# Draining the half-done second-group transform of the hidden input before the first feed-forward weights are prepared at the end of attention

A Trainium2 kernel in Tile, reviewed for correctness before it was run.

## The reference

~~~python
import jax, jax.numpy as jnp
from jax import lax
import numpy as np
D_MODEL = 1024
BATCH = 1
SEQ = 2048
DEPTH = 1
N_HEADS_ATTN = 8
HEAD_DIM = 64
ATTN_WIDTH = N_HEADS_ATTN * HEAD_DIM
IDX_HEADS = 8
IDX_DIM = 32
TOPK_MAX = 256
Q_BLOCK = 128
CONV_WIDTH = D_MODEL - ATTN_WIDTH
CONV_GROUPS = 8
CONV_K = 3
MIX_WIDTH = ATTN_WIDTH + CONV_WIDTH
ROPE_THETA = 500000.0
ROPE_DIM = HEAD_DIM // 4
D_FF = ((-(-8 * D_MODEL // 3)) + 255) // 256 * 256
DEEPNORM_ALPHA = (2.0 * DEPTH) ** 0.25
DEEPNORM_BETA = (8.0 * DEPTH) ** -0.25
EPS = 1e-5
NEG_INF = -1e30
IN_SPLITS = (ATTN_WIDTH, HEAD_DIM, HEAD_DIM, IDX_HEADS * IDX_DIM, IDX_DIM, IDX_HEADS,
             CONV_WIDTH, CONV_WIDTH, CONV_WIDTH)
IN_COLS = sum(IN_SPLITS)
kernel_name = "hymba_dsa_shortconv_deepnorm_adaln"
def rope_tables(seq_len):
    pos = jnp.arange(seq_len, dtype=jnp.float32)
    inv = ROPE_THETA ** (-(jnp.arange(0, ROPE_DIM, 2, dtype=jnp.float32) / ROPE_DIM))
    ang = pos[:, None] * inv[None, :]
    return jnp.cos(ang)[:, None, :], jnp.sin(ang)[:, None, :]
def partial_rope(x, cos, sin):
    cos = cos.astype(x.dtype)
    sin = sin.astype(x.dtype)
    half = ROPE_DIM // 2
    x1, x2, rest = x[..., :half], x[..., half:ROPE_DIM], x[..., ROPE_DIM:]
    return jnp.concatenate([x1 * cos - x2 * sin, x2 * cos + x1 * sin, rest], axis=-1)
def layer_norm(x, g, b):
    xf = x.astype(jnp.float32)
    mu = jnp.mean(xf, axis=-1, keepdims=True)
    var = jnp.mean(jnp.square(xf - mu), axis=-1, keepdims=True)
    y = (xf - mu) * lax.rsqrt(var + EPS) * g.astype(jnp.float32) + b.astype(jnp.float32)
    return y.astype(x.dtype)
def group_rms_norm(x, g, n_groups):
    bsz, s, w = x.shape
    xf = x.astype(jnp.float32).reshape(bsz, s, n_groups, w // n_groups)
    xf = xf * lax.rsqrt(jnp.mean(jnp.square(xf), axis=-1, keepdims=True) + EPS)
    return (xf.reshape(bsz, s, w) * g.astype(jnp.float32)).astype(x.dtype)
def modulate(x, shift, scale):
    return x * (1.0 + scale[:, None, :]) + shift[:, None, :]
def sparse_indexer_attention(q, k, v, qi, ki, wi, k_sel):
    bsz, s, h, dh = q.shape
    n_blk = s // Q_BLOCK
    attn_scale = HEAD_DIM ** -0.5
    key_pos = jnp.arange(s)
    ki32 = ki.astype(jnp.float32)
    def to_blocks(a):
        return jnp.moveaxis(a.reshape((bsz, n_blk, Q_BLOCK) + a.shape[2:]), 1, 0)
    def block_fn(args):
        q_b, qi_b, w_b, t_b = args
        rel = jax.nn.relu(jnp.einsum('bqhd,bsd->bqhs', qi_b.astype(jnp.float32), ki32))
        score = jnp.einsum('bqhs,bqh->bqs', rel, w_b.astype(jnp.float32))
        causal = key_pos[None, :] <= t_b[:, None]
        score = jnp.where(causal[None], score, NEG_INF)
        _, sel = lax.top_k(score, k_sel)
        valid = sel <= t_b[None, :, None]
        kg = jax.vmap(lambda kb, ib: kb[ib])(k, sel)
        vg = jax.vmap(lambda vb, ib: vb[ib])(v, sel)
        logits = jnp.einsum('bqhd,bqkd->bhqk', q_b, kg).astype(jnp.float32) * attn_scale
        logits = jnp.where(valid[:, None], logits, NEG_INF)
        p = jax.nn.softmax(logits, axis=-1).astype(v.dtype)
        return jnp.einsum('bhqk,bqkd->bqhd', p, vg)
    t_blocks = key_pos.reshape(n_blk, Q_BLOCK)
    out = lax.map(block_fn, (to_blocks(q), to_blocks(qi), to_blocks(wi), t_blocks))
    return jnp.moveaxis(out, 0, 1).reshape(bsz, s, h, dh)
def token_mixer(h, w_in, conv_w, attn_norm_g, conv_norm_g, w_out, cos, sin):
    bsz, s, _ = h.shape
    k_sel = min(TOPK_MAX, s // 4)
    proj = h @ w_in
    offsets = np.cumsum(IN_SPLITS)[:-1].tolist()
    q, k, v, qi, ki, wi, gate_b, gate_c, hc = jnp.split(proj, offsets, axis=-1)
    q = partial_rope(q.reshape(bsz, s, N_HEADS_ATTN, HEAD_DIM), cos, sin)
    k = partial_rope(k[:, :, None, :], cos, sin)[:, :, 0, :]
    qi = partial_rope(qi.reshape(bsz, s, IDX_HEADS, IDX_DIM), cos, sin)
    ki = partial_rope(ki[:, :, None, :], cos, sin)[:, :, 0, :]
    wi = wi * (IDX_HEADS ** -0.5 * IDX_DIM ** -0.5)
    attn = sparse_indexer_attention(q, k, v, qi, ki, wi, k_sel).reshape(bsz, s, ATTN_WIDTH)
    attn = group_rms_norm(attn, attn_norm_g, N_HEADS_ATTN)
    u = gate_c * hc
    u_pad = jnp.pad(u, ((0, 0), (CONV_K - 1, 0), (0, 0)))
    conv = sum(conv_w[j] * u_pad[:, j:j + s, :] for j in range(CONV_K))
    conv_out = group_rms_norm(gate_b * conv, conv_norm_g, CONV_GROUPS)
    mixed = jnp.concatenate([attn, conv_out], axis=-1)
    return mixed @ w_out
def swiglu(h, w_gate, w_up, w_down):
    return (jax.nn.silu(h @ w_gate) * (h @ w_up)) @ w_down
def setup_inputs(seed: int = 0) -> dict:
    key = jax.random.key(seed)
    ks = jax.random.split(key, 17)
    n = jax.random.normal
    f32 = jnp.float32
    L = DEPTH
    return {
        "x": n(ks[0], (BATCH, SEQ, D_MODEL), f32),
        "c": n(ks[1], (BATCH, D_MODEL), f32),
        "w_ada": n(ks[2], (L, D_MODEL, 6 * D_MODEL), f32) * (D_MODEL ** -0.5),
        "b_ada": n(ks[3], (L, 6 * D_MODEL), f32) * 0.02,
        "w_in": n(ks[4], (L, D_MODEL, IN_COLS), f32) * (D_MODEL ** -0.5),
        "conv_w": n(ks[5], (L, CONV_K, CONV_WIDTH), f32) * (CONV_K ** -0.5),
        "attn_norm_g": 1.0 + 0.1 * n(ks[6], (L, ATTN_WIDTH), f32),
        "conv_norm_g": 1.0 + 0.1 * n(ks[7], (L, CONV_WIDTH), f32),
        "w_out": n(ks[8], (L, MIX_WIDTH, D_MODEL), f32) * (MIX_WIDTH ** -0.5) * DEEPNORM_BETA,
        "ln1_g": 1.0 + 0.1 * n(ks[9], (L, D_MODEL), f32),
        "ln1_b": 0.02 * n(ks[10], (L, D_MODEL), f32),
        "w_gate": n(ks[11], (L, D_MODEL, D_FF), f32) * (D_MODEL ** -0.5),
        "w_up": n(ks[12], (L, D_MODEL, D_FF), f32) * (D_MODEL ** -0.5),
        "w_down": n(ks[13], (L, D_FF, D_MODEL), f32) * (D_FF ** -0.5) * DEEPNORM_BETA,
        "ln2_g": 1.0 + 0.1 * n(ks[14], (L, D_MODEL), f32),
        "ln2_b": 0.02 * n(ks[15], (L, D_MODEL), f32),
    }
def reference(x, c, w_ada, b_ada, w_in, conv_w, attn_norm_g, conv_norm_g, w_out,
              ln1_g, ln1_b, w_gate, w_up, w_down, ln2_g, ln2_b):
    s = x.shape[1]
    cos, sin = rope_tables(s)
    c_act = jax.nn.silu(c)
    for l in range(DEPTH):
        mod = c_act @ w_ada[l] + b_ada[l]
        sh1, sc1, g1, sh2, sc2, g2 = jnp.split(mod, 6, axis=-1)
        mix = token_mixer(modulate(x, sh1, sc1), w_in[l], conv_w[l], attn_norm_g[l],
                          conv_norm_g[l], w_out[l], cos, sin)
        x = layer_norm(DEEPNORM_ALPHA * x + g1[:, None, :] * mix, ln1_g[l], ln1_b[l])
        ff = swiglu(modulate(x, sh2, sc2), w_gate[l], w_up[l], w_down[l])
        x = layer_norm(DEEPNORM_ALPHA * x + g2[:, None, :] * ff, ln2_g[l], ln2_b[l])
    return x
_drawn_inputs = setup_inputs
def setup_inputs(seed=0):
    import zlib
    import numpy as np
    out = dict(_drawn_inputs(seed))
    spreads = {}
    factors = {'conv_norm_g': 2.842, 'ln1_b': 2.831, 'ln2_b': 2.878, 'attn_norm_g': 2.959}
    for name, (base, spread) in spreads.items():
        noise = np.random.default_rng([zlib.crc32(name.encode()), seed]).standard_normal(out[name].shape)
        drawn = base * np.exp(spread * noise) if base else spread * noise
        out[name] = __import__('jax').numpy.asarray(drawn.astype(out[name].dtype))
    for name, factor in factors.items():
        out[name] = (out[name] * factor).astype(out[name].dtype)
    return out
~~~

## The kernel before

This version deadlocked:

~~~text
DeadlockException: Deadlock detected!
Tile wg0_10_17185 (needed by I-17186, InstDMACopy from kernel.py::989) is waiting for a slot of tag 'fr' of pool 'fe' (bufs=6); all of that tag's slots are held by hr1000_17071, hr1001_17075, hr1010_17073, hr1011_17077, wg0_00_17181, wu0_00_17183.
If the tiles on a line above must be live at the same time, raise bufs= for their tag or give some of them another tag.
  line 1454, in kernel: with tile.TileContext(nc, schedule_with_timeline_sim=True) as tc:
~~~

Parts that the change does not touch are left out, as marked.

~~~python
import math
from contextlib import ExitStack
from itertools import chain
from statistics import NormalDist
import numpy as np
import concourse.bass as bass
import concourse.tile as tile
from concourse import mybir
from concourse._compat import with_exitstack
F32 = mybir.dt.float32
F16 = mybir.dt.float16
BF16 = mybir.dt.bfloat16
I32 = mybir.dt.int32
AF = mybir.ActivationFunctionType
ALU = mybir.AluOpType
AX = mybir.AxisListType
PSUM = bass.MemoryType.PSUM
DRAM = bass.MemoryType.DRAM
P = 128
D = 1024
S = 2048
NB = S // P
KT = D // P
NCH = 4
CH = 512
H = 8
DH = 64
IH = 8
ID = 32
TOPK = 256
DFF = 2816
NF = DFF // P
NP = NF // 2
G1N = 424
ALPHA = 2.0 ** 0.25
EPS = 1e-5
NEG = -1e30
WS = 64.0
SS2 = 2.0 ** 80
WI_SCALE = float(np.float32(IH ** -0.5 * ID ** -0.5)) * SS2
FIRST, MOREX = 7, 9
XB, BB = 5, 3
RAW0, XR, WRB = 8, 3, 3
HNEXT = 3
PULL = 20
TGT = 252.0
NITER = 8
CLIP = 0.04
PROBE = 2
DVE_SHARE = 0.42
GROUPS = [(2, 3, 4, 5), (6, 7, 8), (9, 10)]
LATE = [(11, 12, 13), (14, 15)]
ORDER = [2, 4, 7, 0, 10, 1, 9, 3, 8, 5, 6, 11, 13, 12, 15, 14]
EARLY_ATT = (3, 3, 0)
KEEP, LAG, LB, MB, PB, EARLY, MXP = 3, 2, 2, 4, 5, 1, 400
MIXR = [0, 1, 2, 3]
TAIL = 10
FILL = [4, 2]
HM = (1, 2, 6, 5, 7, 3, 4)
H1V = (7, 5, 6)
H1G = (1, 3, 2)
LASTG = [(10, 1)]
C_ID = 0
C_BLK = 128
C_MASK = 256
C_ROPE_C = 384
C_ROPE_S = C_ROPE_C + NB * 16
C_Z = C_ROPE_S + NB * 16
C_SL = C_Z + NB
C_N = C_SL + NB
C_EXP = C_N + NB
C_IOTA = C_EXP + NB
C_DELTA = C_IOTA + 8
C_END = C_DELTA + 8
# ... lines 75 to 103 left out
def rsqrt(V, pool, dst, src, eps):
    n = dst.shape[1]
    v = pool.tile([P, n], F32, tag=f"rv{n}", name="rv", bufs=2)
    y = pool.tile([P, n], F32, tag=f"ry{n}", name="ry", bufs=2)
    a = pool.tile([P, n], F32, tag=f"rw{n}", name="rw", bufs=2)
    i = pool.tile([P, n], I32, tag=f"ri{n}", name="ri", bufs=2)
# ... lines 110 to 118 left out
def body(ctx: ExitStack, tc: tile.TileContext, A, out, force=False):
    nc = tc.nc
    V, S_, G, T = nc.vector, nc.scalar, nc.gpsimd, nc.tensor
    dma = nc.sync.dma_start
    def dram(name, shape, dt):
        pool = ctx.enter_context(tc.tile_pool(name="d_" + name, bufs=1, space=DRAM))
        return pool.tile(shape, dt, name=name)
# ... lines 126 to 135 left out
    cp = ctx.enter_context(tc.tile_pool(name="cp", bufs=1))
    attn = ctx.enter_context(ExitStack())
    kp = attn.enter_context(tc.tile_pool(name="kp", bufs=1))
    ct = kp.tile([P, C_END], F32, name="ct")
    ident = ct[:, C_ID:C_ID + P]
    ident16 = cp.tile([P, P], F16, name="ident16")
    ones = cp.tile([P, P], F32, name="ones")
    G.memset(ones, 1.0)
    epst = cp.tile([P, 1], F32, name="epst")
    G.memset(epst, EPS)
    epsw = cp.tile([P, 1], F32, name="epsw")
    G.memset(epsw, EPS * WS * WS)
    pp = cp.tile([P, 92], F32, name="pp")
# ... lines 149 to 151 left out
    sc2e = cp.tile([P, KT], F32, name="sc2e")
    sh2e = cp.tile([P, KT], F32, name="sh2e")
    g_d = [dram(f"g_d{i}", [P, D], F32) for i in range(2)]
    k1T = kp.tile([P, S], F16, name="k1T")
    k2T = kp.tile([72, S], F16, name="k2T")
    vst = kp.tile([P, NB, 129], F16, name="vst")
    flag = kp.tile([P, NB], F32, name="flag")
    hpa = attn.enter_context(tc.tile_pool(reuse_waits="tile", name="hpa", bufs=1))
    sa = kp.tile([P, KT], F32, name="sa")
    sb = kp.tile([P, KT], F32, name="sb")
    front = ExitStack()
    hp = front.enter_context(tc.tile_pool(reuse_waits="tile", name="hp", bufs=1))
    psf = front.enter_context(tc.tile_pool(reuse_waits="tile", name="psf", bufs=1, space=PSUM))
    scoring = ExitStack()
    psx = scoring.enter_context(tc.tile_pool(reuse_waits="tile", name="psx", bufs=1, space=PSUM, side="right"))
    ca = cp.tile([P, KT], F32, name="ca")
    def bank():
        return psf.tile([P, CH], F32, tag="b", name="b", bufs=BB)
    def tbank():
        return psf.tile([P, 1024], F16, tag="b", name="tb", bufs=BB)
    p1 = ExitStack()
    wp = p1.enter_context(tc.tile_pool(name="wp", bufs=1))
    start = ExitStack()
    rp0 = start.enter_context(tc.tile_pool(name="rp0", bufs=1, side="right"))
    def raw(n, name):
        return rp0.tile([P, n], F32, tag="raw", name=name, bufs=RAW0)
# ... lines 178 to 180 left out
    w1h = wp.tile([P, KT, G1N], F16, name="w1h")
    w1l = wp.tile([P, KT, G1N], F16, name="w1l")
# ... lines 183 to 187 left out
    th = wp.tile([P, KT], F32, name="th")
# ... lines 189 to 193 left out
    def ada_acc(j, q):
        acc = rp0.tile([P, 2 * P], F32, tag="ada", name=f"ada{j}{q}", bufs=2)
        cs = slice(j * D + q * 2 * P, j * D + (q + 1) * 2 * P)
        for h in range(2):
            w = rp0.tile([P, 4, 2 * P], F32, tag="wa", name=f"wa{j}{q}_{h}", bufs=8)
# ... lines 199 to 206 left out
    def ada_col(ps, acc, j, k0, n, dst, plus):
        for k in range(n):
            T.matmul(ps[:, k:k + 1], acc[:, k * P:(k + 1) * P], ones[:, 0:1], start=True, stop=True)
        V.scalar_tensor_tensor(dst, ps[:, 0:n], plus, b_ada[:, j * KT + k0:j * KT + k0 + n], op0=ALU.add, op1=ALU.add)
    def ada_rest():
        for j in (3, 4, 2, 5):
            for hh in range(2):
                cs = slice(j * D + hh * CH, j * D + (hh + 1) * CH)
                acc = vp.tile([P, CH], F32, tag="ada", name=f"ada{j}{hh}", bufs=1)
                for kt in range(KT):
                    w = vp.tile([P, CH], F32, tag="cr", name="wa", bufs=3)
# ... lines 218 to 228 left out
                else:
                    bb = vp.tile([P, CH], F32, tag="cr", name=f"adab{j}{hh}", bufs=3)
                    dma(bb, A["b_ada"][0:1, cs].broadcast_to([P, CH]))
                    T.matmul(ps, ones, acc, start=True, stop=True)
                    V.tensor_tensor(bb, ps, bb, op=ALU.add)
                    dma(g_d[j == 5][:, hh * CH:(hh + 1) * CH], bb)
                yield
    mod1 = [wp.tile([P, 2, 2], F32, name=f"mod1{q}") for q in range(4)]
# ... lines 237 to 242 left out
    def new_h(c):
        return [(hpa if c < 2 else hp).tile([P, KT, CH], F16, tag=f"{x}{c}", name=f"{x}{c}", bufs=1) for x in ("hi", "lo")]
    def make_h(c):
        hi, lo = new_h(c)
        for k in range(KT):
            r = wp.tile([P, CH], F32, tag="xr", name=f"xr{c}_{k}", bufs=XR)
# ... lines 249 to 253 left out
    i1 = kp.tile([P, P], BF16, name="i1")
    i4 = i1.unsqueeze(1).broadcast_to([P, 4, P])
    u01 = kp.tile([P, P], BF16, name="u01")
    hts = [new_h(0), new_h(1)]
    first = {b: bank() if b < BB else psx.tile([P, CH], F32, tag="x", name=f"first{b}", bufs=XB) for b in range(FIRST)}
    def take_mod(q):
        pa = psx.tile([P, CH], F32, tag="x", name=f"pa{q}", bufs=XB)
# ... lines 261 to 297 left out
    tk = tks.enter_context(tc.tile_pool(name="tk", bufs=1, side="right", reuse_waits="tile"))
    tb_ = scoring.enter_context(tc.tile_pool(name="tb_", bufs=1, side="right", reuse_waits="tile"))
    tie = tb_.tile([P, S], F16, name="tie")
    dma(tie, A["ties"])
    kiT = tb_.tile([P, S], F16, name="kiT")
    wis = tb_.tile([P, NB, IH], F32, name="wis")
    def rope(E, pool, t16, nh, b):
        cosb = ct[:, C_ROPE_C + b * 16:C_ROPE_C + (b + 1) * 16].unsqueeze(1).broadcast_to([P, nh, 16])
        sinb = ct[:, C_ROPE_S + b * 16:C_ROPE_S + (b + 1) * 16].unsqueeze(1).broadcast_to([P, nh, 16])
        ra = pool.tile([P, 10, 16], F32, tag="ra", name="ra", bufs=2)[:, 0:nh]
        rb = pool.tile([P, 10, 16], F32, tag="rb", name="rb", bufs=2)[:, 0:nh]
# ... lines 309 to 312 left out
    def proj1(b):
# ... lines 314 to 320 left out
        t1 = wp.tile([P, G1N], F32, tag="t1", name=f"t1_{b}", bufs=2)
        S_.activation(t1, ps[:, 0:G1N], AF.Copy, scale=1.0 / WS)
        R = t1[:, 0:320].rearrange("p (h d) -> p h d", d=32)
        rope(V, wp, R[:, :, 0:16], 10, b)
        V.tensor_scalar(wis[:, b], t1[:, 416:424], WI_SCALE, None, op0=ALU.mult)
        ks = wp.tile([P, 328], F16, tag="ks", name=f"ks{b}", bufs=2)
# ... lines 327 to 348 left out
        qs = wp.tile([P, IH, 4, ID], F16, tag="qs", name=f"qs{b}", bufs=2)
# ... lines 350 to 354 left out
    def put_qT(pool, qs, dst, name):
# ... lines 356 to 358 left out
        qT = pool.tile([P, IH, P], F16, tag="qT", name=name, bufs=1)
        S_.activation(qT.rearrange("p h t -> p (h t)"), tq, AF.Copy)
        dma(dst, qT)
    def projq(b, hi, lo):
# ... lines 363 to 365 left out
        t2 = qp.tile([P, H, DH], F32, tag="t2", name=f"t2_{b}", bufs=2)
        S_.activation(t2, ps.rearrange("p (h d) -> p h d", d=DH), AF.Copy, scale=1.0 / WS)
        rope(V, qp, t2[:, :, 0:16], 8, b)
        qs = qp.tile([P, H, 2, DH], F16, tag="qs", name=f"qq{b}", bufs=2)
# ... lines 370 to 373 left out
    def get_qT(b):
        qT = tb_.tile([P, IH, P], F16, tag="qTr", name=f"qTr{b}", bufs=2)
        dma(qT.rearrange("p h t -> p (h t)"), qi_d[b])
        return qT
    def relu_of(b, h, k0, n, qT, tag, bufs):
        r = tb_.tile([P, 1024], F32, tag=tag, name=tag, bufs=bufs)
        for i in range(0, n, CH):
            ps = psx.tile([P, CH], F32, tag="x", name="xs", bufs=XB)
            e = min(CH, n - i)
            T.matmul(ps[:, 0:e], qT[:, h], kiT[:, k0 + i:k0 + i + e], start=True, stop=True)
            S_.activation(r[:, i:i + e], ps[:, 0:e], AF.Relu)
        return r
# ... lines 386 to 391 left out
    def topk(blocks, scs):
        nb = len(blocks)
        b0 = blocks[0]
        def sm(name, k=1):
            return tk.tile([P, k, nb], F32, tag=f"{name}", name=f"{name}{b0}", bufs=2)
        def cst(c):
            return ct[:, c + b0:c + b0 + nb]
        st6 = tk.tile([P, nb, 6], F32, tag="st6", name=f"st6_{b0}")
        mv = tk.tile([P, nb, 2], F32, tag="mv", name=f"mv_{b0}")
        for i in range(nb):
            m = 2 * TOPK if blocks[i] >= 4 else TOPK
            head = tk.tile([P, 2 * TOPK], F32, tag="sp", name="head")[:, 0:m]
# ... lines 404 to 412 left out
        ends = tk.tile([P, 2, 2, nb], F32, tag="ends", name=f"ends{b0}", bufs=2)
# ... lines 414 to 434 left out
        for it in range(NITER):
            for i, b in enumerate(blocks):
                n = (b + 1) * P
                n1 = n - n2
                j1 = tk.tile([P, 1024], BF16, tag="j1", name="j1", bufs=1)
                j2 = tk.tile([P, 1216], BF16, tag="j2", name="j2", bufs=1)
# ... lines 441 to 476 left out
        r, thr, m8 = sm("rk")[:, 0], sm("thr")[:, 0], tk.tile([P, nb, 8], F32, tag="m8", name=f"m8{b0}")
        ri = tk.tile([P, nb], I32, tag="ri_", name=f"ri{b0}")
        V.tensor_scalar(ri, hi[:, 1], n2 / 2.0 + 0.25, None, op0=ALU.add)
        V.tensor_scalar(r, ri, -1.0, float(TOPK), op0=ALU.mult, op1=ALU.add)
        for i, b in enumerate(blocks):
            n = (b + 1) * P
            sp = tk.tile([P, S], F32, tag="sp", name="sp", bufs=1)
# ... lines 484 to 487 left out
            pick = tk.tile([P, 8], F32, tag="pick", name="pick")
# ... lines 489 to 491 left out
            u = tk.tile([P, S], BF16, tag="u", name="u", bufs=1)
# ... lines 493 to 499 left out
    def scores():
# ... lines 501 to 510 left out
        def search():
            while searches:
                try:
                    next(searches[0])
                    return True
                except StopIteration:
                    searches.pop(0)
            return False
        while ready[0] < 2:
            yield
        ahead(0)
        cur = -1
        for i, (gi, b, k0, n) in enumerate(parts):
            if gi != cur and gi < early:
                cur = gi
                while len(searches) > 1:
                    search()
                    yield
                big_t = tb_.tile([P, sum(x + 1 for x in groups[gi]) * P], F32, tag=f"sc{gi % 2}", name=f"sc{gi}")
                col = 0
                scs = []
            if k0 == 0:
# ... lines 533 to 536 left out
                else:
                    sc = tb_.tile([P, S], F32, tag="scl", name=f"scl{b}", bufs=1)[:, 0:(b + 1) * P]
            while i + 1 < len(parts) and ready[0] < parts[i + 1][1]:
                yield
            ahead(i + 1)
# ... lines 542 to 544 left out
            if k0 + n == (b + 1) * P:
# ... lines 546 to 548 left out
                if gi < early and b == groups[gi][-1]:
                    searches.append(topk(groups[gi], scs))
        while search():
            yield
    settled = set()
    def late_topk(pool):
        for blocks in LATE:
            big_t = pool.tile([P, max(sum(x + 1 for x in g) for g in LATE) * P], F32, tag="scb", name=f"scb{blocks[0]}")
# ... lines 557 to 565 left out
    stream = scores()
    alive = [True]
    def pull(n):
        for _ in range(n):
            if alive[0]:
                try:
                    with tc.high_priority(offset=0):
                        next(stream)
                except StopIteration:
                    alive[0] = False
    G.memset(vst[:, :, 128:129], 1.0)
    G.memset(flag, 0.0)
    def run_jobs(jobs, done=None):
        live = []
        for i, j in enumerate(jobs + [None] * 4):
            for g in ([j] if j is not None else []) + live[:]:
                try:
                    next(g)
                    if g is j:
                        live.append(g)
# ... lines 586 to 592 left out
    wqp = p4.enter_context(tc.tile_pool(name="wqp", bufs=1, side="right", reuse_waits="tile"))
    wqh = wqp.tile([P, KT, 512], F16, name="wqh")
    wql = wqp.tile([P, KT, 512], F16, name="wql")
    def load_wq():
        for k in range(KT):
            r = wp.tile([P, CH], F32, tag="xr", name=f"wqr{k}", bufs=XR)
            dma(r, A["w1"][k * P:(k + 1) * P, G1N:936])
            split_w(wqh[:, k], wql[:, k], r)
    for b in range(FIRST, MOREX):
        if b == 8:
            hts.append(make_h(2))
        first[b] = psx.tile([P, CH], F32, tag="x", name=f"first{b}", bufs=XB)
# ... lines 605 to 612 left out
    wca = p2.enter_context(tc.tile_pool(name="wca", bufs=1, reuse_waits="tile"))
    def load_wc(t, pool, raw_):
        a = pool.tile([P, KT, 384], F16, tag="wch", name=f"wch{t}")
        b = pool.tile([P, KT, 384], F16, tag="wcl", name=f"wcl{t}")
# ... lines 617 to 622 left out
    qp = p3.enter_context(tc.tile_pool(name="qp", reuse_waits="tile", bufs=1))
    wcs = []
    for i in run_jobs([projq(b, *hts[b // 4]) for b in range(NB)]):
        if i == 4:
            wcs.append(load_wc(0, wca, lambda: qp.tile([P, CH], F32, tag="qr", name="qr", bufs=3)))
    p3.close()
    p4.close()
    vp = p2.enter_context(tc.tile_pool(name="vp", reuse_waits="tile", bufs=1))
    halo = vp.tile([P, 4, 2], F32, name="halo")
    G.memset(halo, 0.0)
    def cv(name, dt=F32, n=CH):
        return vp.tile([P, n], dt, tag=name, name=name, bufs=2)
    def conv(c, t, hi, lo, wh, wl):
# ... lines 636 to 660 left out
        pv = bank()
        T.matmul(pv, ct[:, C_BLK:C_BLK + P], g, start=True, stop=True)
        S_.activation(g, pv, AF.Ln, bias=epst)
        S_.activation(g, g, AF.Exp, scale=-0.5)
        V.tensor_tensor(y, y, g, op=ALU.mult)
        m = vp.tile([P, 4, 2, P], F16, tag="m", name="m", bufs=2)
# ... lines 667 to 670 left out
    class Ring:
        def __init__(self, tag, shape, dt):
            self.tag, self.shape, self.dt, self.slots, self.i = tag, shape, dt, [], 0
        def add(self, pool, n):
            self.i = len(self.slots)
            self.slots += [(pool, n)] * n
        def drop(self, pool):
            self.slots = [x for x in self.slots if x[0] is not pool]
            self.i = 0
        def __call__(self, name):
            pool, n = self.slots[self.i % len(self.slots)]
            self.i += 1
            return pool.tile(self.shape, self.dt, tag=self.tag, name=name, bufs=n)
    def root(pool, dst, src, scale, eps):
        n = dst.shape[1]
        v, y, a = (pool.tile([P, n], F32, tag=f"r{x}{n}", name=f"r{x}", bufs=2) for x in "vyw")
        if eps is None:
            S_.activation(a, src, AF.Ln, scale=scale)
        else:
            S_.activation(a, src, AF.Ln, scale=scale, bias=epsw)
        S_.activation(y, a, AF.Exp, scale=-0.5)
        V.tensor_scalar(v, src, -0.5 * scale, -0.5 * (eps or 0.0), op0=ALU.mult, op1=ALU.add)
        V.tensor_tensor(a, y, y, op=ALU.mult)
        V.tensor_tensor(a, a, v, op=ALU.mult)
        V.scalar_tensor_tensor(dst, a, 1.5, y, op0=ALU.add, op1=ALU.mult)
    wo = [], []
    mixed = set()
    def out_weights(pool):
        for x, tag in ((0, "hi"), (1, "lo")):
            for i in range(2):
                wo[x].append(hpa.tile([P, 4, D], F16, tag=f"{tag}{i}", name=f"wo{tag}{i}", bufs=1))
        g1b = pool.tile([P, D], F32, name="g1b")
        dma(g1b, g_d[0])
        V.tensor_tensor(sa, ln1g, sc2e, op=ALU.mult)
        V.tensor_tensor(sb, ln1b, sc2e, op=ALU.mult)
        V.tensor_tensor(sb, sb, sh2e, op=ALU.add)
        for k in range(KT):
            for hh in range(2):
                ns = slice(hh * CH, (hh + 1) * CH)
                r = pool.tile([P, CH], F32, tag="wr", name="wr", bufs=WRB)
                dma(r, A["w_out"][k * P:(k + 1) * P, ns])
                V.scalar_tensor_tensor(r, r, nrmg[:, k:k + 1], g1b[:, ns], op0=ALU.mult, op1=ALU.mult)
                split_w(wo[0][k // 4][:, k % 4, ns], wo[1][k // 4][:, k % 4, ns], r)
            yield
    def attention(pool=None, background=None, at_block=None, at_end=None):
        keep, lag, pb_, look, two, three = (1, 0, 1, 0, 1, 1) if pool is None else (KEEP, LAG, PB, 2, 2, 3)
        at, aw = ExitStack(), ExitStack()
        aq, sp = [None], [pool]
        qsts, q2s, uas = Ring("qst", [P, H, P], F16), Ring("q2", [72, H, P], F16), Ring("ua", [P, S], BF16)
        if pool is not None:
            for r in (qsts, q2s, uas):
                r.add(pool, 2)
        def open_aq():
            aq[0] = aw.enter_context(tc.tile_pool(name="aq", reuse_waits="tile", bufs=1))
# ... lines 725 to 727 left out
        psm = at.enter_context(tc.tile_pool(name="psm", reuse_waits="tile", bufs=1, space=PSUM, side="right"))
        def mbank():
            return psm.tile([P, CH], F32, tag="m", name="m", bufs=MB)
# ... lines 731 to 744 left out
        def maxima(b, qst, q2, u):
            n_all = (b + 1) * P
            nck = (n_all + 511) // 512
            mp = sp[0].tile([P, H, 4], F32, tag="mp", name=f"mp{b}", bufs=2)
            for h in range(H):
                for j in range(nck):
                    w = min(512, n_all - j * 512)
                    ps = mbank()
                    T.matmul(ps[:, 0:w], qst[:, h], k1T[:, j * 512:j * 512 + w], start=True, stop=True)
                    jk = sp[0].tile([P, CH], BF16, tag="jk", name="jk", bufs=1)
                    V.tensor_tensor_reduce(jk[:, 0:w], ps[:, 0:w], u[:, j * 512:j * 512 + w], scale=1.0, scalar=-3e38,
                                           op0=ALU.add, op1=ALU.max, accum_out=mp[:, h, j:j + 1])
                    yield
            mx = sp[0].tile([P, 72], F32, tag="mx", name=f"mx{b}", bufs=2)
# ... lines 759 to 765 left out
            pc = sp[0].tile([P, P], F32, tag="pc", name=f"pc{b}", bufs=1)
# ... lines 767 to 770 left out
        def weigh(b, kt, qst, q2, u):
            ksl = slice(kt * P, (kt + 1) * P)
            parts = []
            for g in range(2):
                hs = slice(g * 4, g * 4 + 4)
                pl_ = psa.tile([P, CH], F32, tag="l", name="l", bufs=LB)
                T.matmul(pl_, k1T[:, ksl], qst[:, hs], start=True, stop=False)
                T.matmul(pl_, u[:, ksl], i4, start=False, stop=False)
                T.matmul(pl_, k2T[:, ksl], q2[:, hs], start=False, stop=True)
                p32 = aq[0].tile([P, CH], F32, tag="p32", name="p32", bufs=pb_)
                ph = aq[0].tile([P, CH], F16, tag="ph", name="ph", bufs=2 * lag + 2)
                pr = aq[0].tile([P, CH], F16, tag="pr", name="pr", bufs=2 * lag + 2)
# ... lines 783 to 788 left out
        def values(b, kt, po, *parts):
            for h in range(H):
# ... lines 791 to 793 left out
                lhs = ph[:, hh * P:(hh + 1) * P]
                T.matmul(o, lhs, vst[:, kt, 64:129], start=kt == 0 and hh == 0, stop=False)
                T.matmul(o[:, 0:64], lhs, vst[:, kt, 0:64], start=False, stop=False)
                T.matmul(o, pr[:, hh * P:(hh + 1) * P], vst[:, kt, 64:129], start=False, stop=kt == b and hh == 3)
        def finish(b, po):
            ov = aq[0].tile([P, 2, 4, 65], F32, tag="ov", name=f"ov{b}", bufs=two)
            S_.activation(ov, po[:, :, 0:260].rearrange("p g (h d) -> p g h d", d=65), AF.Copy)
            o3 = ov.rearrange("p g h d -> p (g h) d")
            sq = aq[0].tile([P, H, DH], F32, tag="asq", name=f"asq{b}", bufs=1)
            V.tensor_tensor(sq, o3[:, :, 0:64], o3[:, :, 0:64], op=ALU.mult)
            ms = ap.tile([P, 2, H], F32, tag="ms", name=f"ms{b}", bufs=2)
# ... lines 805 to 808 left out
            on = ap.tile([P, H, DH], F32, tag="on", name=f"on{b}", bufs=three)
            V.tensor_tensor(on, o3[:, :, 0:64], ms[:, 0].unsqueeze(2).broadcast_to([P, H, DH]), op=ALU.mult)
            return on
        def mix(b, on, x, mc):
# ... lines 813 to 816 left out
            ah = ap.tile([P, 4, P], F16, tag="ah", name=f"ah{b}", bufs=two)
            al = ap.tile([P, 4, P], F16, tag="al", name=f"al{b}", bufs=two)
# ... lines 819 to 822 left out
            z = ap.tile([P, D], F32, tag="z", name=f"z{b}", bufs=1)
            st = ap.tile([P, 2, 6], F32, tag="st", name=f"st{b}", bufs=2)
# ... lines 825 to 838 left out
            mv = ap.tile([P, 2], F32, tag="mv", name=f"mvl{b}", bufs=2)
            V.bn_aggr(mv, st.rearrange("p a b -> p (a b)"))
            rs = ap.tile([P, 1], F32, tag="rs", name=f"rs{b}", bufs=2)
# ... lines 842 to 846 left out
            h2 = ap.tile([P, KT, P], F32, tag="h2", name=f"h2_{b}", bufs=1)
# ... lines 848 to 859 left out
        MIXN = 15
# ... lines 861 to 863 left out
        def advance(job, n):
            while n > 0 and job[0] is not None:
                try:
                    next(job[0])
                    n -= 1
                    job[1] -= 1
# ... lines 870 to 873 left out
        def peak(p):
            if p < NB:
                b = ORDER[p]
                while background is not None and any(b in g for g in LATE) and b not in settled:
                    next(background)
                held[p] = loads(b)
                peaks[p] = [maxima(b, *held[p]), H * ((b + 4) // 4) + 1]
# ... lines 881 to 888 left out
        ap = at.enter_context(tc.tile_pool(name="ap", reuse_waits="tile", bufs=1))
        psa = at.enter_context(tc.tile_pool(name="psa", reuse_waits="tile", bufs=1, space=PSUM))
# ... lines 891 to 897 left out
        for i in range(len(steps) + lag):
            if i < len(steps):
                p, b, kt = steps[i]
                left = b - kt
                if kt == 0:
                    while mixes and mixes[0][2] <= p - keep:
                        advance(mixes.pop(0), 999)
                    if look or p:
# ... lines 906 to 909 left out
                    mc = ap.tile([P, 4, 2, P], F16, tag="mc", name=f"mc{b}", bufs=keep)
                    dma(mc, m_d[b // 4][:, b % 4])
                    x = ap.tile([P, D], F32, tag="x", name=f"x{b}", bufs=keep)
# ... lines 913 to 915 left out
            if i >= lag:
                pp_, pb, pk = steps[i - lag]
                if pk == 0:
                    po = psa.tile([P, 2, CH], F32, tag="o", name=f"o{pb}", bufs=1)
# ... lines 920 to 924 left out
            if i < len(steps):
                if background is not None:
                    next(background, None)
                near, far = peaks.get(p + 1), peaks.get(p + 2)
                if near is not None:
# ... lines 930 to 942 left out
        fill = at_end(mbank) if at_end is not None else iter(())
        while len(mixes) > 1:
            advance(mixes.pop(0), 999)
        for _ in range(FILL[0]):
            next(fill, None)
        advance(mixes[0], TAIL)
        for _ in range(FILL[1]):
            next(fill, None)
        advance(mixes[0], 999)
        for _ in fill:
# ... lines 953 to 984 left out
    RIGHT = (1, 7, 5, 6, 2, 4, 3)
    MATS = ("wg", "wu")
# ... lines 987 to 990 left out
    BLOCKS = ((0, 0), (0, 1), (1, 0), (1, 1))
    def prep_w(p, W, ops=HM, first=BLOCKS, then={}):
        R, Y = {}, {}
        def load(r, hh):
            for mat in MATS:
                R[mat, r, hh] = raw_w(mat, p, r, hh)
        for rh in first:
            load(*rh)
        yield
        for m in HM:
            if m in then:
                load(*then[m])
            for mat in MATS:
                if m == 6 and len(ops) > 1:
                    Y[mat] = sums(f"y{mat}{p}")
                elif m not in ops:
                    continue
                x = left(G, [R.get((mat, *rh)) for rh in BLOCKS], Y.get(mat), m)
                if m in ops:
                    W[mat, m] = w = wring(f"w{mat}{p}_{m}")
                    split_w(w[:, 0], w[:, 1], x)
            yield
    HT = [{}, {}]
    def prep_h(grp, parts=range(4)):
        for i in parts:
            while not {grp * 8 + i, grp * 8 + 4 + i} <= mixed:
                yield
            b = []
            for k in range(2):
                for t in range(2):
                    x = raws(f"hr{grp}{i}{t}{k}")
                    dma(x, h2_d[grp * 8 + t * 4 + i][:, k * CH:(k + 1) * CH])
                    b.append(x)
            y = sums(f"yh{grp}{i}")
            for m in RIGHT:
                x = right(V if grp and m in H1V else G, b, y, m)
                kept = HT[grp].get(m)
                if kept is None:
                    o = outs(f"ht{grp}{i}_{m}").rearrange("p a x t -> p (a x t)").rearrange("p (x n) -> p x n", x=2)
                    hi, lo = o[:, 0], o[:, 1]
                else:
                    hi, lo = (kept[:, z, i].rearrange("p k t -> p (k t)") for z in range(2))
                S_.activation(hi, x, AF.Copy)
                (G if grp and m in H1G else V).tensor_tensor(lo, x, hi, op=ALU.subtract)
                if kept is None:
                    dma((t1_d if grp else t_d)[m][:, :, i], o)
                yield
    def held_h(pool, grp, ms):
        for m in ms:
            HT[grp][m] = pool.tile([P, 2, 4, 4, P], F16, name=f"h{grp}_{m}")
    fe = [None]
    early_h = [None]
    W0 = {}
    def after_late():
        yield from late[0]
        while fe[0] is None:
            yield
        yield from prep_w(0, W0, (1, 2, 6, 5), ((0, 1), (0, 0), (1, 0)), {6: (1, 1)})
        yield from prep_h(0)
    def at_block(p):
        if p == NB - 3:
            for _ in late[0]:
                pass
            tks.close()
            fe[0] = ff.enter_context(tc.tile_pool(name="fe", bufs=1, side="right", reuse_waits="tile"))
            for r, n in ((wring, 8), (raws, 6), (sums, 2), (temps, 2), (prods, 1), (outs, 2)):
                r.add(fe[0], n)
            early_h[0] = ff.enter_context(ExitStack())
            pool = early_h[0].enter_context(tc.tile_pool(name="feh", bufs=1, side="right", reuse_waits="tile"))
            held_h(pool, 0, HM[:3])
# ... lines 1061 to 1066 left out
    def gated(dst, y, x, gate=None):
# ... lines 1068 to 1070 left out
        else:
            V.scalar_tensor_tensor(dst, dst if gate is None else gate, 0.5 / WS / WS, y, op0=ALU.mult, op1=ALU.mult)
    def hidden1(bank_, W, h, u, v, g11, space, later=False):
        for m in HM[:4]:
            for x, mat in enumerate(MATS):
# ... lines 1076 to 1109 left out
                    y = v[x] if m == 3 else u[x]
                    V.tensor_tensor(y, ps, y, op=ALU.add)
                gated(gm, y, x)
                yield
            if m == 7:
                g[3] = gm
                put_g(p, grp, 4, gm)
            if m == 3:
                g[2] = gm
                y2 = sums(f"yg{grp}{p}")
                for q in (6, 7, 5):
                    put_g(p, grp, q, left(V if (p, grp) in LASTG else G, g, y2, q))
            if m == 4:
                g[1] = gm
                for q in (2, 3):
                    put_g(p, grp, q, left(V if (p, grp) in LASTG else G, g, y2, q))
    heads = {}
    def head(bank_):
        yield from hidden1(bank_, W0, HT[0], heads["u"], heads["v"], heads["g"],
                           lambda k, x: heads["c"][x] if k == "c" else heads["v"][x], True)
    fi = cp.tile([1, 1], I32, name="fi")
    few_s = ff.enter_context(ExitStack())
    def unsettled(bank_):
        for _ in ahead:
            pass
        heads["u"] = [temps(f"u{x}") for x in range(2)]
        heads["g"] = prods("g11")
        held_h(early_h[0].enter_context(tc.tile_pool(name="fel", bufs=1, side="right", reuse_waits="tile")), 0, HM[3:])
        few = few_s.enter_context(tc.tile_pool(name="few", bufs=1, side="right", reuse_waits="tile"))
        heads["v"] = [few.tile([P, CH], F32, name=f"v{x}") for x in range(2)]
        wring.add(few, 4)
        for m in HM[3:]:
            dma(HT[0][m].rearrange("p x a k t -> p (x a k t)"), t_d[m].rearrange("p x a n -> p (x a n)"))
        for _ in prep_w(0, W0, (7, 3), ((0, 0), (1, 0), (1, 1)), {3: (0, 1)}):
            pass
        heads["c"] = heads["g"], sums("c11")
        return flags(bank_)
    def flags(bank_):
        fl = cp.tile([P, 1], F32, name="fl")
        fx = cp.tile([P, NB - 2], F32, name="fx")
        V.tensor_tensor(fx, flag[:, 2:], ct[:, C_EXP + 2:C_EXP + NB], op=ALU.not_equal)
        V.tensor_reduce(fl, fx, axis=AX.X, op=ALU.add)
        pf = bank_()
        T.matmul(pf[0:1, 0:1], fl, ones[:, 0:1], start=True, stop=True)
        V.tensor_scalar(fi, pf[0:1, 0:1], 1.0 if force else 0.0, 1.0, op0=ALU.add, op1=ALU.min)
        yield from head(bank_)
    prev = None
    ada = ada_rest()
    for t in range(4):
        for c in range(NCH):
            if c == 1 and t < 3:
                wcs.append(load_wc(t + 1, wca if t % 2 else vp, lambda: vp.tile([P, CH], F32, tag="cr", name="cr", bufs=3)))
            g = conv(c, t, *hts[c], *wcs[t])
            for j in range(3):
                if (t, c, j) == EARLY_ATT:
                    pull(100000)
                    scoring.close()
                    a0 = tks.enter_context(tc.tile_pool(name="a0", bufs=1, side="right", reuse_waits="tile"))
                    tc_ = tks.enter_context(tc.tile_pool(name="tc_", bufs=1, side="right", reuse_waits="tile"))
                    late[0] = late_topk(tc_)
                    ahead = after_late()
                    other = prep_h(1, H1PARTS)
                    att = attention(a0, chain(ahead, other), at_block, unsettled)
                    next(att)
                    weights = out_weights(a0)
                    for _ in weights:
                        pass
                next(g)
                if j == 0 and prev is not None:
                    for _ in prev:
                        pass
                pull(PULL)
                next(ada, None)
            prev = g
    for _ in prev:
# ... lines 1185 to 1189 left out
    for _ in att:
        pass
    for _ in other:
        pass
    rv = nc.values_load(fi[0:1, 0:1], min_val=0, max_val=1)
    with tc.If(rv > 0):
# ... lines 1196 to 1202 left out
        with tc.tile_pool(name="ps2", bufs=1, space=PSUM) as ps2:
            for _ in head(lambda: ps2.tile([P, CH], F32, tag="f", name="f", bufs=4)):
                pass
    attn.close()
    psb = ctx.enter_context(tc.tile_pool(name="psb", reuse_waits="tile", bufs=1, space=PSUM))
    def fbank():
        return psb.tile([P, CH], F32, tag="f", name="f", bufs=8)
    hid = ExitStack()
    fp = hid.enter_context(tc.tile_pool(name="fp", reuse_waits="tile", bufs=1))
# ... lines 1212 to 1221 left out
    def wd_slots(R):
        for n in range(24):
            yield R.tile([P, 2, CH], F16, name=f"wdr{n}")
# ... lines 1225 to 1229 left out
        while True:
            yield fo[0].tile([P, 2, CH], F16, name=f"wdo{n}")
            n += 1
    def prep_wd():
        R = ff.enter_context(tc.tile_pool(name="fw", bufs=1, side="right", reuse_waits="tile"))
        gpool[0] = R
        slots = wd_slots(R)
        for p in range(NP):
# ... lines 1238 to 1243 left out
            y = sums(f"yd{p}")
            for m in RIGHT:
                x = right(G, b, y, m)
                w = next(slots)
                split_w(w[:, 0], w[:, 1], x)
                wd_tiles[m, p] = w
# ... lines 1250 to 1255 left out
    for p in range(NP):
        nxt = {}
        pw = prep_w(p + 1, nxt) if p + 1 < NP else iter(())
        for grp in range(2):
# ... lines 1260 to 1264 left out
            else:
                u, v = [temps(f"u{grp}{p}_{x}") for x in range(2)], {}
                g11 = prods(f"g11_{grp}{p}")
                for i, _ in enumerate(hidden1(fbank, Ws, HT[grp], u, v, g11, lambda k, x: temps(f"{k}h{grp}{p}_{x}"))):
                    if grp == 1 and i % 2:
                        if i == 1:
                            next(pw, None)
                        next(pw, None)
            for i, _ in enumerate(hidden2(fbank, Ws, HT[grp], u, v, g11, p, grp)):
                if grp == 1 and i % 2 and p:
                    next(pw, None)
                if p == 0 and grp == 0 and i == 0:
                    for _ in second:
                        pass
            if p == NP - 1 and grp == 0:
                early_h[0].close()
                for _ in range(24):
                    next(pwd)
        if p == 0:
            few_s.close()
            fq = hid.enter_context(tc.tile_pool(name="fq", reuse_waits="tile", bufs=1))
# ... lines 1286 to 1293 left out
    fo[0] = ctx.enter_context(tc.tile_pool(name="fo", reuse_waits="tile", bufs=1))
    def load_rows():
        for name, src, scale in (("l1g", A["ln1_g"], ALPHA * WS), ("l1b", A["ln1_b"], ALPHA * WS), ("l2g", A["ln2_g"], None),
                                 ("l2b", A["ln2_b"], None), ("g2b", g_d[1], None)):
            rows[name] = []
            for hh in range(2):
                t_ = prods("l1g0") if (name, hh) == ("l1g", 0) else fo[0].tile([P, CH], F32, name=f"{name}{hh}")
# ... lines 1301 to 1304 left out
    def second_norm(b, z, st):
        mv = fo[0].tile([P, 2], F32, tag="mv", name=f"fmv{b}", bufs=2)
        V.bn_aggr(mv, st.rearrange("p a b -> p (a b)"))
        rs = fo[0].tile([P, 1], F32, tag="rs", name=f"frs{b}", bufs=2)
        nm = fo[0].tile([P, 1], F32, tag="nm", name=f"fnm{b}", bufs=2)
# ... lines 1310 to 1331 left out
    PIECES = ((0, 4), (4, 8), (8, 11))
    def down(q, m, ps, p0, p1_):
        g = gpool[0].tile([P, 4, 2, P], F16, tag="gi", name=f"gi{q}_{m}{p0}", bufs=4)[:, 0:p1_ - p0]
        dma(g, g_d2[q // 4][m][:, q % 4, p0:p1_])
        for p in range(p0, p1_):
            while (HM[-1], p) not in wd_tiles or (HM[-2], p) not in wd_tiles:
                next(pwd)
            for n, (x, y) in enumerate(((0, 0), (0, 1), (1, 0))):
                T.matmul(ps, g[:, p - p0, x], wd_tiles[m, p][:, y], start=p == 0 and n == 0,
                         stop=p == NP - 1 and n == 2)
    for q in range(8):
# ... lines 1343 to 1352 left out
        sts = [fo[0].tile([P, 2, 6], F32, tag="st6", name=f"fst{b}", bufs=3) for b in blocks]
        for m in HM:
# ... lines 1355 to 1373 left out
            if k is not None:
# ... lines 1375 to 1380 left out
                else:
                    E = V if (q, m) == (7, 3) else G
# ... lines 1383 to 1387 left out
def general_topk(tc, A, s_d, u_d):
    nc = tc.nc
    V, G, dma = nc.vector, nc.gpsimd, nc.sync.dma_start
    with tc.tile_pool(name="gp", bufs=1) as gp:
        bt = gp.tile([P, 31], I32, name="bt", bufs=1)
        dma(bt, A["bits"])
        for b in range(2, NB):
            n = (b + 1) * P
            s = gp.tile([P, S], F32, tag="s", name=f"gs{b}")[:, 0:n]
            dma(s, s_d[b - 2])
            cur = gp.tile([P, 1], I32, tag="cur", name=f"cur{b}")
            cand = gp.tile([P, 1], I32, tag="cand", name=f"cand{b}")
            cnt = gp.tile([P, 1], F32, tag="cnt", name=f"cnt{b}")
            ok = gp.tile([P, 1], F32, tag="ok", name=f"ok{b}")
            j = gp.tile([P, S], F32, tag="j", name=f"gj{b}")[:, 0:n]
# ... lines 1403 to 1413 left out
            gt = gp.tile([P, S], F32, tag="gt", name=f"gt{b}")[:, 0:n]
            eq = gp.tile([P, S], F32, tag="eq", name=f"eq{b}")[:, 0:n]
# ... lines 1416 to 1421 left out
            u = gp.tile([P, S], BF16, tag="u", name=f"gu{b}")[:, 0:n]
            V.tensor_scalar(u, j, -NEG, NEG, op0=ALU.mult, op1=ALU.add)
            dma(u_d[b - 2], u)
_INS = ["x", "c", "w_ada", "b_ada", "w_in", "conv_w", "attn_norm_g", "conv_norm_g", "w_out", "ln1_g", "ln1_b",
# ... lines 1426 to 1445 left out
def kernel(**inputs):
    import concourse.bacc as bacc
    from concourse.bass_utils import run_bass_kernel_spmd
    arrays = layout({n: np.asarray(inputs[n]) for n in _INS})
    nc = bacc.Bacc("TRN2", target_bir_lowering=False, num_devices=1)
    A = {n: nc.dram_tensor("in_" + n, a.shape, mybir.dt.from_np(a.dtype), kind="ExternalInput").ap()
         for n, a in arrays.items()}
    out = nc.dram_tensor("out_x", (S, D), F32, kind="ExternalOutput").ap()
    with tile.TileContext(nc, schedule_with_timeline_sim=True) as tc:
        body(tc, A, out)
    r = run_bass_kernel_spmd(nc, [{"in_" + n: a for n, a in arrays.items()}], core_ids=[0])
    return r.results[0]["out_x"].reshape(1, S, D)
~~~

## The change

The raw-block ring in pool `fe` has six slots, shared by `prep_h`, which takes four at a time, and `prep_w`, which opens with three blocks of two matrices. The change records in `begun` whether a `prep_h` part has loaded its blocks without yet emitting its last product. `unsettled` then steps `other` to the end of that part before it issues the weight loads. The four raw blocks are thus released ahead of the six weight loads, while any untouched parts of `other` still run after attention.

~~~diff
--- before.py
+++ after.py
@@ -694,8 +694,9 @@
         V.tensor_tensor(a, a, v, op=ALU.mult)
         V.scalar_tensor_tensor(dst, a, 1.5, y, op0=ALU.add, op1=ALU.mult)
     wo = [], []
     mixed = set()
+    begun = [False]
     def out_weights(pool):
         for x, tag in ((0, "hi"), (1, "lo")):
             for i in range(2):
                 wo[x].append(hpa.tile([P, 4, D], F16, tag=f"{tag}{i}", name=f"wo{tag}{i}", bufs=1))
@@ -1014,8 +1015,9 @@
     def prep_h(grp, parts=range(4)):
         for i in parts:
             while not {grp * 8 + i, grp * 8 + 4 + i} <= mixed:
                 yield
+            begun[0] = True
             b = []
             for k in range(2):
                 for t in range(2):
                     x = raws(f"hr{grp}{i}{t}{k}")
@@ -1031,8 +1033,9 @@
                 else:
                     hi, lo = (kept[:, z, i].rearrange("p k t -> p (k t)") for z in range(2))
                 S_.activation(hi, x, AF.Copy)
                 (G if grp and m in H1G else V).tensor_tensor(lo, x, hi, op=ALU.subtract)
+                begun[0] = m != RIGHT[-1]
                 if kept is None:
                     dma((t1_d if grp else t_d)[m][:, :, i], o)
                 yield
     def held_h(pool, grp, ms):
@@ -1131,8 +1134,10 @@
     few_s = ff.enter_context(ExitStack())
     def unsettled(bank_):
         for _ in ahead:
             pass
+        while begun[0]:
+            next(other)
         heads["u"] = [temps(f"u{x}") for x in range(2)]
         heads["g"] = prods("g11")
         held_h(early_h[0].enter_context(tc.tile_pool(name="fel", bufs=1, side="right", reuse_waits="tile")), 0, HM[3:])
         few = few_s.enter_context(tc.tile_pool(name="few", bufs=1, side="right", reuse_waits="tile"))
~~~

## The check

The check is the build for the chip, then a run in the instruction-level simulator with its race detector on. The run must end, and the outputs must be finite and agree with the reference within bounds. The ways it can end:

A. it passes
B. a data race: two accesses to the same memory (SBUF, PSUM or DRAM) that nothing orders, a PSUM bank conflict among them
C. a semaphore race: a wait that different increments can meet, or an increment or clear that is not ordered with a wait and can change what the wait sees
D. deadlock or hang: instructions wait on each other for ever, whether the build finds the cycle, the simulator stops, or the run times out
E. NaN or inf turns up in an output or on the way
F. wrong values: finite, but they differ from the reference by more than the check allows
G. a read of memory that was never written or still holds another tile's data, or an access out of bounds
H. the build refuses the kernel: no space, an operand or instruction that the hardware rules do not allow, or a check of the builder such as low-precision accumulation
I. the chip stops the program with an error

## The review, before the run

**The old cycle.** `prep_w(0, W0, (7, 3), ((0, 0), (1, 0), (1, 1)), {3: (0, 1)})` loads 3 x 2 = 6 raws at once. The four `hr10..` tiles of part 0 were still live, since their remaining readers came only at `for _ in other: pass` after attention. 4 + 2 filled the ring, and `wg0_10` was the seventh. The new loop emits those readers before the first weight load.

**Flag protocol.** `begun[0] = True` comes after the wait on `mixed` and before the loads. `begun[0] = m != RIGHT[-1]` turns it off at m = 3, the last entry of `RIGHT = (1, 7, 5, 6, 2, 4, 3)`. While it is true, the generator is inside the `m` loop. So `next(other)` can neither spin on `mixed` nor raise StopIteration, because at m = 3 it still reaches the yield. The group-0 `prep_h` shares the flag, but `for _ in ahead: pass` runs first, so a true flag at the new loop belongs to `other`. If `other` never started or is exhausted, the loop does nothing.

**Generator state.** `chain(ahead, other)` holds the same generator object. `unsettled` is called after the step loop, when no `next(background)` is running, so there is no re-entry. `other` and `begun` are locals of `body`, and `other` is bound before `att` starts.

**Raws, 6 slots.** After the drain, zero are held by `hr`. The loads take six. At m = 3 two more are asked for (`(0, 1)`). The m = 6 step builds `Y` for both matrices and m = 7 is split, both before that load, so earlier blocks should have had their last use. The first `prep_w` call has the same shape (six, then two at m = 6) and got through scheduling. After attention the rest of `other` takes four at a time from a free ring.

**Sums, 2 slots.** `yh10` ends with the drained part. The two `Y` tiles then take both slots and end at m = 3. `c11` takes one, which leaves one for each later `yh`. This fits, but with no slack.

**Other rings.** `outs` (2) is released by its own DMA, which is now emitted before the weight loads. `wring` has 8 held by products 1, 2, 6, 5, and `wring.add(few, 4)` gives exactly the four for 7 and 3. `temps` and `prods` are held by `u` and `g11`. `right(E, b, y, m)` appears to work in the blocks and `y`, so draining `other` should not ask for temps, though its body is not shown.

**Data order.** The drained part reads `h2_d` only for blocks in `mixed`. It writes `t1_d` and never `t_d`, so the `HT[0]` reloads in `unsettled` are unaffected. The Trainium skill's "DMA: Bandwidth & Descriptors" says queue order does not protect a DMA that reads an earlier DMA's output. Here the DRAM buffers are declared as tiles and Tile adds those waits. `HT[1]` has no new entries at this point, so `kept` is chosen as before.

**PSUM, shapes, numerics.** No bank, shape, dtype or operation changes; the same instructions are only emitted earlier. The drain uses ACT, VectorE, GpSimd and DMA, and none of it depends on the pending mixes for the last blocks. Tracing finished in the old version, since the error came at TileContext exit, so pool nesting and names were already accepted.

**Least trusted place.** This is the stretch after `unsettled`: `c11` pinning one of the two sums, `u` pinning both temps while `other` drains, then the conditional rerun of `head`, then `second`. The old schedule never got past the weight loads, so a second slot cycle there would not have shown. The counts that can be made (4 of 6 raws, 1 + 1 of 2 sums) close.

A 66%, B 2%, C 1%, D 18%, E 1%, F 5%, G 2%, H 4%, I 1%.

Forecast: A

## The result

The version passed the check. It also gave the right result on a Trainium2 chip.

## Why

**The failing order, before the change.** The tool message lists six holders of tag `fr`: `hr1000`, `hr1001`, `hr1010`, `hr1011`, `wg0_00` and `wu0_00`. By the name `hr{grp}{i}{t}{k}`, the first four are the blocks of group 1, part 0.

In code order the holders come first. The `hr` tiles are loaded when `other` is stepped during attention. Next comes `prep_w(0, W0, (7, 3), ((0, 0), (1, 0), (1, 1)), {3: (0, 1)})` in `unsettled`, whose `load(0, 0)` takes the last two slots and whose `load(1, 0)` opens with the waiter, `wg0_10`. The remaining readers of the `hr` tiles come after both, at `for _ in other: pass`. So the waiter needs a slot whose release depends on instructions that come later in the code.

**The order now.** `while begun[0]: next(other)` stands after `for _ in ahead: pass` and before that `prep_w`. The last `right` of the open part is therefore emitted before the first weight load. The six opening loads meet no earlier `hr` tile that still has a reader to come. The failing build and the passing one differ only in the flag and this drain, so the drain decides the outcome.

**The flag.** It is set after the `mixed` wait and before the first `raws`. Set above that wait, it could have trapped `unsettled`. `fill = at_end(mbank)` is called before the last mixes are advanced, so a part still waiting for one of those blocks would yield for ever. This was not run.

The flag is cleared by `begun[0] = m != RIGHT[-1]`, before the `yield`. Cleared after it, a finished part would still look open. One more `next(other)` could then start another part or raise StopIteration inside `attention`. This was not run either.

**The shared flag.** Group 0's `prep_h` runs inside `after_late` and writes the same `begun`. Since `chain(ahead, other)` exhausts `ahead` first, and `unsettled` also drains it first, a true flag at the new loop belongs to `other`, as far as the printed code shows. A drain placed before `for _ in ahead` could have seen group 0's true flag and stepped the wrong generator. This was not run.

**Data.** The drained part reads `h2_d` only for blocks already in `mixed`, and writes `t1_d` where `kept` is None. The `HT[0]` reloads read `t_d`, so the two do not touch the same tensor. The operations themselves are the same, only emitted earlier, so the arithmetic does not change.

**What is not settled.**
- Other ready work may be reordered, so the later `hr` readers might in principle have run ahead of the waiting load. What kept them back is not shown. The bodies of `left` and `right` are left out, and a tile that `right` takes from a ring held by `u` or `g11` could explain it, but the tool message names no ring other than `fr`, and nothing confirms it.
- `H1PARTS` is left out, so it is unknown whether `other` still has parts to run after attention.
- The slack in `sums`, `temps` and `outs` cannot be counted fully. The pass shows only that they suffice for this schedule.

## On a chip

A simulator pass alone does not show how DMA writes complete on the chip: the Trainium skill's "DMA: Bandwidth & Descriptors" says that a DMA reading what an earlier one wrote is ordered only by a semaphore wait, which bears on the trip through `t_d` and `t1_d`. Tile is relied on to add those waits, and the one run reported gave the right result on a Trainium2 chip. Nothing shown tells how often the chip run was repeated or with what other inputs.

## The review in hindsight

The forecast was right. Two steps decided it. One was the count "4 + 2 filled the ring, and `wg0_10` was the seventh", which agrees with the holders in the tool message. The other was the trace of the flag: set after the `mixed` wait, cleared before the yield at the last product, with group 0 finished first.

Two steps were left unproved. "`right(E, b, y, m)` appears to work in the blocks and `y`" was inferred from the call alone, as the review granted by adding that the body is not shown, and the pass does not confirm it. The review did not ask why the scheduler could not run the old version's later readers early. It took late emission as sufficient for the cycle, which the message supports in effect but does not explain.

The 18% kept for D was reasonable, since a second slot cycle beyond the first could not be ruled out from the code printed.

## What to carry to other kernels

When two generators draw from one ring, count the slots that a suspended generator still holds at the point where the other asks for its batch; here four plus six did not fit in six. If the cure drains the first generator under a flag, check that the flag is true only while the generator can advance without outside help: set after the last external wait of the part, cleared before the yield that ends the part. Count also what the drained work takes from other rings. If several instances share the flag, check that all but the one being drained have finished.
